# A change to a kernel

A Trainium2 kernel in Tile. Each change is traced through the code before it is run; then its result is given, and at the end why.

## The inputs

From the reference program:

~~~python
D_MODEL = 1024
BATCH = 1
SEQ = 512
DEPTH = 2
HEAD_DIM = 64
ROPE_THETA = 10000.0
RMS_EPS = 1e-6
N_BRANCH = 3
A_HEADS = 6
A_WIDTH = A_HEADS * HEAD_DIM
A_BLOCK = 256
A_TOPK = 3
A_QCHUNK = 32
B_HEADS = 6
B_WIDTH = B_HEADS * HEAD_DIM
B_KV_DIM = HEAD_DIM
B_TOPK = 256
B_IDX_HEADS = 4
B_IDX_DIM = HEAD_DIM
B_QCHUNK = 128
C_GROUPS = ((128, 1), (512, 4), (2048, 16))
C_SLOTS = 4
C_HEADS = C_SLOTS * len(C_GROUPS)
C_WIDTH = C_SLOTS * HEAD_DIM
C_BLOCK = 128
IN_SPLITS = (A_WIDTH, A_WIDTH, A_WIDTH, A_WIDTH,
             B_WIDTH, B_KV_DIM, B_KV_DIM, B_WIDTH, B_IDX_HEADS * B_IDX_DIM, B_IDX_DIM, B_IDX_HEADS,
             C_HEADS * HEAD_DIM, C_HEADS * HEAD_DIM, C_HEADS * HEAD_DIM, C_WIDTH,
             N_BRANCH * D_MODEL)
IN_WIDTH = sum(IN_SPLITS)
IN_OFFSETS = tuple(int(o) for o in np.cumsum(IN_SPLITS)[:-1])
kernel_name = 'hybrid_moba_dsa_dilated_gated'
_drawn_inputs = setup_inputs
def setup_inputs(seed: int = 0) -> dict:
    key = jax.random.key(seed)
    ks = jax.random.split(key, 8)
    x = jax.random.normal(ks[0], (BATCH, SEQ, D_MODEL), jnp.float32)
    norm_g = 1.0 + 0.02 * jax.random.normal(ks[1], (DEPTH, D_MODEL), jnp.float32)
    w_in = jax.random.normal(ks[2], (DEPTH, D_MODEL, IN_WIDTH), jnp.float32) * D_MODEL ** -0.5
    w_br_a = jax.random.normal(ks[3], (DEPTH, A_WIDTH, D_MODEL), jnp.float32) * A_WIDTH ** -0.5
    w_br_b = jax.random.normal(ks[4], (DEPTH, B_WIDTH, D_MODEL), jnp.float32) * B_WIDTH ** -0.5
    w_br_c = jax.random.normal(ks[5], (DEPTH, C_WIDTH, D_MODEL), jnp.float32) * C_WIDTH ** -0.5
    w_out = jax.random.normal(ks[6], (DEPTH, D_MODEL, D_MODEL), jnp.float32) * D_MODEL ** -0.5
    final_norm_g = 1.0 + 0.02 * jax.random.normal(ks[7], (D_MODEL,), jnp.float32)
    return {'x': x, 'norm_g': norm_g, 'w_in': w_in, 'w_br_a': w_br_a, 'w_br_b': w_br_b,
            'w_br_c': w_br_c, 'w_out': w_out, 'final_norm_g': final_norm_g}
def setup_inputs(seed=0):
    import zlib
    import numpy as np
    out = dict(_drawn_inputs(seed))
    spreads = {}
    factors = {'norm_g': 5.536, 'final_norm_g': 2.867}
    for name, (base, spread) in spreads.items():
        noise = np.random.default_rng([zlib.crc32(name.encode()), seed]).standard_normal(out[name].shape)
        drawn = base * np.exp(spread * noise) if base else spread * noise
        out[name] = jnp.asarray(drawn.astype(out[name].dtype))
    for name, factor in factors.items():
        out[name] = (out[name] * factor).astype(out[name].dtype)
    return out
~~~

## The kernel

This version passes the check below. Parts that the changes do not touch are left out, as marked.

~~~python
import heapq
from contextlib import ExitStack
import numpy as np
import concourse.bass as bass
import concourse.tile as tile
from concourse import mybir
from concourse._compat import with_exitstack
F32 = mybir.dt.float32
FR = mybir.dt.float32r
AF = mybir.ActivationFunctionType
ALU = mybir.AluOpType
AX = mybir.AxisListType
P = 128
T = 512
D = 1024
KD = 8
BIAS = (2.0, 2.0)
LAT = (0.13, 0.2)
WARM = 10
VRUNS = ((0, 0, 3), (1, 0, 3), (0, 3, 5), (1, 3, 5), (0, 5, 8), (1, 5, 8), (2, 0, 8), (3, 0, 8))
EARLY = 0.6
XPRI = (0, 0.3, 1.6, 4.3)
ORDER = "CV K I V Q D0 D1 A1 CW T C01 C00 gC gA gB A0 AB0 AB1 AB2 AA0 AA1 VR C1 C2 A2 AA2 B1 B0 MX B2"
DEPTH = 2
HD = 64
EPS = 1e-6
BIG = 1.0e37
FILL = -3.0e38
GONE = -3.4e38
TAKEN = -3.2e38
A_Q, A_K, A_V, A_G = 0, 384, 768, 1152
B_Q, B_K, B_V, B_G = 1536, 1920, 1984, 2048
I_Q, I_K, I_W = 2432, 2688, 2752
C_Q, C_K, C_V, C_G = 2756, 3524, 4292, 5060
M_G = 5316
class Buf:
    def __init__(self, tag, shape, dt, name):
        self.tag, self.shape, self.dt, self.name = tag, shape, dt, name
        self.t = None
        self.writers, self.readers = [], []
        self.uses = 0
        self.free_at = None
class Part:
    def __init__(self, buf, at, tok):
        self.buf, self.at, self.tok = buf, at, tok
    @property
    def t(self):
        return self.buf.t[:, self.at:self.at + 8]
class Op:
    __slots__ = ("eng", "ns", "fn", "bufs", "allocs", "deps", "ndeps", "succ", "pri", "lag", "idx", "start", "end", "ready", "name", "alt", "port")
class Plan:
    def __init__(self, slots):
        self.ops, self.slots, self.any_order = [], slots, ("u", "st")
    def add(self, eng, ns, fn, r=(), w=(), pri=0.0, lag=0.0, after=(), name="", alt=None, port=False):
        o = Op()
        o.alt = {eng: (ns, fn, 0.0)}
        if alt is not None:
            o.alt[alt[0]] = alt[1:]
        o.eng, o.ns, o.fn, o.pri, o.lag, o.idx, o.name = eng, ns, fn, pri, lag, len(self.ops), name
        o.allocs, o.succ, o.ready, o.port = [], [], 0.0, port
        deps = {}
        for b in r:
            for x in b.writers:
                deps[x.idx] = (x, False)
        for b in w:
            for x in b.readers:
                if x.idx not in deps:
                    deps[x.idx] = (x, False)
            for x in b.writers[-1:]:
                if x.idx not in deps:
                    deps[x.idx] = (x, x.eng == eng and len(x.alt) == 1 and alt is None)
            if not b.writers and b.tag is not None:
                o.allocs.append(b)
        for x in after:
            if x.idx not in deps:
                deps[x.idx] = (x, x.eng == eng)
        o.deps = list(deps.values())
        o.bufs = list({id(b): b for b in (*r, *w)}.values())
        for b in o.bufs:
            b.uses += 1
        for b in r:
            b.readers.append(o)
        for b in w:
            b.writers.append(o)
        o.ndeps = len(o.deps)
        for x, order in o.deps:
            x.succ.append((o, order))
        self.ops.append(o)
        return o
# ... lines 90 to 104 left out
        port = [0.0]
        def begin(e, o):
            s = max(clock[e], o.ready)
            return max(s, port[0]) if e == "pool" or (o.port and e == "dve") else s
# ... lines 109 to 166 left out
    def emit(self, pools, bufs):
        for o in self.order:
            for b in o.allocs:
                b.t = pools[b.tag].tile(b.shape, b.dt, name=b.name, tag=b.tag, bufs=bufs[b.tag])
            o.fn()
def n_mm(n, width):
    return n * max(0.417 * width + 13.3, 109.0)
def n_pair(n, width):
    return n / 2 * max(0.417 * width + 23.0, 111.0)
def n_dve(n, two=False):
    return 0.52 * n + 165 if two else 1.045 * n + 150
def n_act(n, fn=False):
    return 0.84 * n + (290 if fn else 165)
def n_pool(n):
    return 2.15 * n + 190
@with_exitstack
def hybrid_kernel(ctx: ExitStack, tc, x, norm_g, w_in, w_br_a, w_br_b, w_br_c, w_out, final_norm_g,
                  k_ident, k_cos, k_sin, k_tri, k_band, k_res, k_sel, out):
    nc = tc.nc
    SLOTS = {"u": 40, "pt": 4, "p": 4, "rt": 6, "z": 3, "ws": 4, "wh": 7, "wl": 7, "st": 8, "yt": 4, "mx": 3,
             "pp": 3, "sc": 2, "tp": 2, "pv": 1}
    plan = Plan(SLOTS)
    add = plan.add
    sb = ctx.enter_context(tc.tile_pool(name="sb", bufs=1))
    psum = ctx.enter_context(tc.tile_pool(name="psum", bufs=1, space=bass.MemoryType.PSUM))
    pools = {t: (psum if t in ("pp", "sc", "tp", "pv") else sb) for t in SLOTS}
    counter = [0]
    def buf(tag, shape, dt=F32, name="t"):
        counter[0] += 1
        return Buf(tag, shape, dt, f"{name}_{counter[0]}")
    def fixed(shape, dt, name):
        b = Buf(None, shape, dt, name)
        b.t = sb.tile(shape, dt, name=name, tag=name)
        return b
    def token(name):
        return Buf(None, None, None, name)
    ident = fixed([P, P], F32, "ident")
# ... lines 204 to 208 left out
    sel = fixed([P, 6, P], FR, "sel")
    scol = fixed([P, 1], F32, "scol")
    invd = fixed([P, 4], F32, "invd")
# ... lines 212 to 215 left out
    x1tok = [[token(f"x1_{t}{b}") for b in range(2)] for t in range(4)]
    xs = [[None, None] for _ in range(4)]
    h_hi = sb.tile([P, KD, T], FR, name="h_hi", tag="h_hi")
    h_lo = sb.tile([P, KD, T], FR, name="h_lo", tag="h_lo")
    hT = [[token(f"hT{t}_{n}") for n in range(4)] for t in range(4)]
    hall = [x_ for y_ in hT for x_ in y_]
    mixt = fixed([P, 96], F32, "mixt")
    stc = [None] + [fixed([P, 4, 8], F32, f"stc{g}") for g in (1, 2)]
    stat = lambda g, b, k, h: mixt.t[:, 8 * b + 4 * k + h:8 * b + 4 * k + h + 1] if g == 0 else stc[g].t[:, b, 4 * k + h:4 * k + h + 1]
    mtok = [token(f"mix{g}") for g in range(3)]
    sdram = [[tc.dram_tile([T, 8], F32, name=f"sd{l}{g}") for g in range(2)] for l in range(DEPTH)]
    sdtok = [[token(f"sd{l}{g}") for g in range(2)] for l in range(DEPTH)]
    stok = [[[token(f"stc{g}_{b}_{h}") for h in range(4)] for b in range(4)] for g in range(3)]
    fixed([P, 96], F32, "gap")
    def dma(dst, src, b, ns=100, lag=2000.0, r=(), pri=0.0, after=()):
        return add("sp", ns, lambda: nc.sync.dma_start(dst(), src()), r=r, w=[b], pri=pri, lag=lag, after=after)
    fills = []
    grow, half = buf("pt", [P, D], F32, "grow"), buf("rt", [P, T], F32, "half")
    def load_x(l, t, b, after):
        xb = xs[t][b] = buf("u", [P, T], F32, "x")
        src = x[0] if l == 0 else x1
        fn = lambda q: lambda: q.dma_start(xb.t, src[t * P:(t + 1) * P, b * T:(b + 1) * T])
        if l == 0 and t == 0 and b == 1 and not after:
            add("act", 60, fn(nc.scalar), w=[xb], pri=-9e5, lag=2600.0)
        else:
            add("sp", 950 if l == 0 else 700, fn(nc.sync), r=[x1tok[t][b]] if l else (), w=[xb],
                pri=-1e5 + XPRI[t] if t else -3e5, lag=2000.0, after=after)
    for t in range(4):
        for b in range(2):
            load_x(0, t, b, ())
        if t == 0:
            add("act", 60, lambda: nc.scalar.dma_start(grow.t[0:1, :], norm_g[0:1, :]), w=[grow], pri=-8e5, lag=3000.0)
            add("act", 60, lambda: nc.scalar.dma_start(ident.t, k_ident), w=[ident], pri=-7e5, lag=3200.0)
    for b, k in ((cos, k_cos), (sin, k_sin), (tri, k_tri), (band, k_band), (res, k_res)):
        dma(lambda b=b: b.t, lambda k=k: k, b, 300, pri=50)
    for g in range(3):
        s32 = buf("u", [P, 2, P], F32, "s32")
        add("pool", 300, lambda s32=s32: nc.gpsimd.memset(s32.t, 0.0), w=[s32], pri=50)
        for p0 in (4 * g, 32 + 4 * g):
            dma(lambda s32=s32, p0=p0: s32.t[p0:p0 + 4], lambda: k_sel[32:36], s32, 300, pri=50)
        add("act", n_act(256), lambda g=g, s32=s32: nc.scalar.copy(sel.t[:, 2 * g:2 * g + 2, :], s32.t), r=[s32], w=[sel], pri=50)
    add("pool", 100, lambda: nc.gpsimd.memset(scol.t[0:64], -0.125), w=[scol])
    add("pool", 100, lambda: nc.gpsimd.memset(scol.t[64:128], 1.0), w=[scol])
    add("pool", 100, lambda: nc.gpsimd.memset(invd.t, 1.0 / D), w=[invd])
    add("pool", 100, lambda: nc.gpsimd.memset(big.t, BIG), w=[big])
    idle = fixed([P, P], mybir.dt.bfloat16, "idle")
    add("pool", 250, lambda: nc.gpsimd.memset(idle.t, 0.0), w=[idle], pri=-5e5)
    warm = buf("pp", [P, T], F32, "warm")
    for _ in range(WARM):
        add("pe", 427, lambda: nc.tensor.matmul(warm.t, idle.t, idle.t[:, 0:1].to_broadcast([P, T]), start=True, stop=True), r=[idle], w=[warm], pri=-5e5, name="warm")
    bias_act = BIAS[0]
    def copy(n, dst, src, r, w, pri, name, two=False):
        add("act", n_act(n), lambda: nc.scalar.copy(dst(), src()), r=r, w=w, pri=pri, name=name,
            alt=("dve", n_dve(n, two), lambda: nc.vector.tensor_copy(dst(), src()), bias_act), port=two)
    def tt(n, dst, a, b, op, r, w, pri, name):
        bias_pool = BIAS[1] if pri > EARLY - 1e5 else 0.0
        add("pool", n_pool(n), lambda: nc.gpsimd.tensor_tensor(dst(), a(), b(), op), r=r, w=w, pri=pri, name=name,
            alt=("dve", n_dve(n), lambda: nc.vector.tensor_tensor(dst(), a(), b(), op), bias_pool), port=True)
    FILL_PRI = 1e6
    fill = [None, 0]
    att = [0]
    def apri():
        att[0] += 1
        return 1000.0 + att[0]
    def pe_fill(ns, fn, r, w, name):
        fill[1] += 1
        o = add("pe", ns, fn, r=r, w=w, pri=FILL_PRI + fill[1], after=[fill[0]] if fill[0] is not None else (), name=name)
        fill[0] = o
        fills.append(o)
        return o
    wcount = [0]
    def load_w(cols, kts, dram, turn=False):
        n = len(kts)
        tot = sum(c[1] for c in cols)
        s = buf("ws", [P, 2, 256], F32, "ws")
        wcount[0] += 1
        pri = wcount[0] - 1e5
# ... lines 293 to 298 left out
        hi = buf("wh", [P, 2, 256], FR, "whi")
# ... lines 300 to 309 left out
        return hi, lo
    def split(src_fn, src, hi_fn, hi, lo_fn, lo, n, pri, psum_src=False):
        copy(n, hi_fn, src_fn, [src], [hi], pri, "hi", not psum_src)
        if psum_src:
            add("dve", n_dve(n), lambda: nc.vector.tensor_tensor(lo_fn(), src_fn(), hi_fn().bitcast(F32), ALU.subtract),
                r=[src, hi] if hi is not lo else [src], w=[lo], pri=pri, name="lo")
        else:
            tt(n, lo_fn, src_fn, lambda: hi_fn().bitcast(F32), ALU.subtract, [src, hi], [lo], pri, "lo")
    def section(cols, dram, nk=KD, **kw):
        return [load_w(cols, list(range(k, min(k + 2, nk))), dram, **kw) for k in range(0, nk, 2)]
    def wide_section(cols, dram, tags=("u", "u"), last=None):
        tiles, tot = [], sum(c[1] for c in cols)
        for k in range(KD):
            if k == KD - 1:
                tags = last or tags
            s = buf("ws", [P, 1, T], F32, "ws")
            wcount[0] += 0.5
            pri = wcount[0] - 1e5
            at = 0
            for c0, cn in cols:
                dma(lambda s=s, at=at, cn=cn: s.t[:, 0, at:at + cn],
                    lambda c0=c0, cn=cn, k=k: dram[k * P:(k + 1) * P, c0:c0 + cn], s, max(100, cn * 2.0), pri=pri)
                at += cn
            hi, lo = buf(tags[0], [P, 1, T], FR, "whi"), buf(tags[1], [P, 1, T], FR, "wlo")
            f = lambda b: b.t[:, :, 0:tot]
            copy(tot, lambda hi=hi: f(hi), lambda s=s: f(s), [s], [hi], pri, "whi", True)
            tt(tot, lambda lo=lo: f(lo), lambda s=s: f(s), lambda hi=hi: f(hi).bitcast(F32), ALU.subtract, [s, hi], [lo], pri, "wlo")
            tiles.append((hi, lo))
        return tiles
    def t_block(sec, lhs, mov, toks, name, nk=KD, t0=0):
        ps = buf("pp", [P, T], F32, "pp")
        for q in range(len(sec)):
            hi, lo = sec[q]
            ks = [k for k in (2 * q, 2 * q + 1) if k < nk]
            def fn(hi=hi, lo=lo, ks=ks):
                o = ps.t[:, t0:]
                for k in ks:
                    a, b = (v[:, t0:] for v in mov(k))
                    nc.tensor.matmul(o, lhs(hi.t, k % 2), a, start=(k == 0), stop=False)
                    nc.tensor.matmul(o, lhs(hi.t, k % 2), b, start=False, stop=False)
                    nc.tensor.matmul(o, lhs(lo.t, k % 2), a, start=False, stop=(k == nk - 1))
            pe_fill(n_mm(3 * len(ks), T - t0), fn, [hi, lo, *toks], [ps], name)
        return ps
    def h_mov(k):
        return h_hi[:, k, :], h_lo[:, k, :]
    def n_block(sec, width, tokfn, toks, name, ps=None, qs=None):
        ps = buf("pp", [P, T], F32, "pp") if ps is None else ps
        n = KD // len(sec)
        for q in range(len(sec)) if qs is None else qs:
            hi, lo = sec[q]
            def fn(hi=hi, lo=lo, q=q):
                for kk in range(n):
                    k = n * q + kk
                    nc.tensor.matmul(ps.t[:, :width], tokfn(h_hi, k), hi.t[:, kk, :width], start=(k == 0), stop=False)
                    nc.tensor.matmul(ps.t[:, :width], tokfn(h_hi, k), lo.t[:, kk, :width], start=False, stop=False)
                    nc.tensor.matmul(ps.t[:, :width], tokfn(h_lo, k), hi.t[:, kk, :width], start=False, stop=(k == KD - 1))
            pe_fill(n_mm(3 * n, width), fn, [hi, lo, *toks], [ps], name)
        return ps
    def rope_group(l, cols, scale, perm, dests, name, t0=0):
        sec = section(cols, w_in[l], turn=True)
        X = t_block(sec, lambda w, k: w[:, k, 0:128], h_mov, hall, name + "x", t0=t0)
        Y = t_block(sec, lambda w, k: w[:, k, 128:256], h_mov, hall, name + "y", t0=t0)
        t = [buf("rt", [P, T], F32, "rt") for _ in range(4)]
        pri = -5e4 + fill[1]
        n = T - t0
        def mul(o, a, c):
            if scale is None:
                add("dve", n_dve(n), lambda: nc.vector.tensor_tensor(o.t[:, t0:], a.t[:, t0:], c.t[:, t0:], ALU.mult), r=[a, c], w=[o], pri=pri, name="rope")
            else:
                s = scale if isinstance(scale, float) else scol
                add("dve", n_dve(n), lambda: nc.vector.scalar_tensor_tensor(
                    o.t[:, t0:], a.t[:, t0:], s if isinstance(s, float) else s.t, c.t[:, t0:], op0=ALU.mult, op1=ALU.mult),
                    r=[a, c] + ([] if isinstance(s, float) else [s]), w=[o], pri=pri, name="rope")
# ... lines 383 to 400 left out
    def split_pair(z, name, pri=None, t0=0):
        hi, lo = buf("u", [P, T], FR, name + "h"), buf("u", [P, T], FR, name + "l")
        pri = -5e4 + fill[1] + 0.5 if pri is None else pri
        split(lambda: z.t[:, t0:], z, lambda: hi.t[:, t0:], hi, lambda: lo.t[:, t0:], lo, T - t0, pri)
        return hi, lo
    def split_heads(z, name, t0=0):
        out_ = []
        pri = -5e4 + fill[1] + 0.5
        n = T - t0
        for f in range(2):
            b = buf("u", [P, T], FR, name)
            r, o = slice(64 * f, 64 * f + 64), slice(64 - 64 * f, 128 - 64 * f)
            copy(n, lambda b=b, r=r: b.t[r, t0:], lambda r=r: z.t[r, t0:], [z], [b], pri, "hi", True)
            add("dve", n_dve(n), lambda b=b, r=r, o=o: nc.vector.tensor_tensor(b.t[o, t0:], z.t[r, t0:], b.t[r, t0:].bitcast(F32), ALU.subtract),
                r=[z], w=[b], pri=pri, name="lo", port=True)
            out_.append(b)
        return out_
# ... lines 418 to 433 left out
    def scores(qp, kp, i, N, koff, name):
        sc = [buf("sc", [P, T], F32, "sc") for _ in range(2)]
        pri = apri()
        def fn():
            for f in range(2):
                for n in range(2):
                    nc.tensor.matmul(sc[f].t[:, :N], qp[f].t[:, i * P:(i + 1) * P], kp[f][n].t[:, koff:koff + N],
                                     start=(n == 0), stop=(n == 1))
        add("pe", n_mm(4, N), fn, r=[*qp, *kp[0], *kp[1]], w=sc, pri=pri, name=name)
        return sc, pri
    def soft(sc, N, mask_fn, mask, nm_fn, s_fn, st, pri):
        p = buf("p", [P, T], F32, "p")
        add("dve", n_dve(N) + 85, lambda: nc.vector.tensor_tensor_reduce(
            p.t[:, :N], sc.t[:, :N], mask_fn(), 1.0, 3.0e38, ALU.add, ALU.min, nm_fn()), r=[sc, mask], w=[p, st], pri=pri, name="mask")
        add("act", n_act(N, True) + 190, lambda: nc.scalar.activation(
            p.t[:, :N], p.t[:, :N], AF.Exp, bias=nm_fn(), scale=-1.0, accum_out=s_fn()), r=[p, st], w=[p, st], pri=pri, name="exp")
        return p
    def guard(sc, st, pri):
        junk = buf("yt", [P, 256], F32, "gj")
        add("act", n_act(256) + 190, lambda: nc.scalar.activation(junk.t, sc.t[:, 0:256], AF.Copy, scale=1.0 / 32, accum_out=st.t[:, 3:4]),
            r=[sc], w=[junk, st], pri=pri, name="gate")
        add("dve", 80, lambda: nc.vector.tensor_scalar(st.t[:, 4:5], st.t[:, 3:4], 0.0, 0.0, op0=ALU.mult, op1=ALU.not_equal),
            r=[st], w=[st], pri=pri, name="tiny")
        add("dve", n_dve(256), lambda: nc.vector.copy_predicated(
            sc.t[:, 0:256], st.t[:, 4:5].bitcast(mybir.dt.uint32).to_broadcast([P, 256]), big.t.to_broadcast([P, 256])),
            r=[sc, st, big], w=[sc], pri=pri, name="guard")
    def y_out(pv, view, n, gate, rows_cols, yh, yl, pri):
        tmp, y = buf("yt", [P, 256], F32, "tmp"), buf("yt", [P, 256], F32, "y")
        for f in range(2):
            r = slice(64 * f, 64 * f + 64)
            copy(n, lambda r=r: tmp.t[r, :n], lambda f=f: view(f, 64), [pv], [tmp], pri, "ycopy")
        for f in range(2):
            r = slice(64 * f, 64 * f + 64)
            add("dve", n_dve(n), lambda f=f, r=r: nc.vector.tensor_tensor(y.t[r, :n], view(f, 0), tmp.t[r, :n], ALU.add),
                r=[pv, tmp], w=[y], pri=pri, name="yadd")
        tt(n, lambda: y.t[:, :n], lambda: y.t[:, :n], lambda: gate.t[:, rows_cols], ALU.mult, [y, gate], [y], pri, "ygate")
        split(lambda: y.t[:, :n], y, lambda: yh.t[:, rows_cols], yh, lambda: yl.t[:, rows_cols], yl, n, pri)
    def attend(kind, l, pr, q, k, V, gates, masks):
        yh, yl = buf("u", [P, T], FR, "yh"), buf("u", [P, T], FR, "yl")
        for half in range(2):
# ... lines 474 to 478 left out
            for i in (2 * half, 2 * half + 1):
                N = (i + 1) * P
# ... lines 481 to 498 left out
                    def ft(p=p, tp=tp, i=i):
                        for j in range(i + 1):
                            nc.tensor.transpose(tp.t[:, j, :], p.t[:, j * P:(j + 1) * P], ident.t)
# ... lines 502 to 513 left out
            if kind == "A":
                for f in range(2):
                    h = 2 * pr + f
                    def fv(f=f, h=h, half=half, pv=pv, pth=pth, ptl=ptl):
                        js = range(2 * half + 2)
                        for j in js:
                            c0 = P if j == 2 * half + 1 else 0
                            vt = V[j][0].t[:, h, :] if h < 4 else V[j][1].t[:, h - 4, :]
                            for n, b in enumerate((pth[f], ptl[f])):
                                nc.tensor.matmul(pv.t[:, f * 256 + c0:f * 256 + 256], vt, b.t[:, j, c0:256],
                                                 start=(j == 0 and n == 0), stop=(j == js[-1] and n == 1))
                    add("pe", n_mm(4 * half + 4, 256), fv, r=[pth[f], ptl[f]] + [V[j][0 if h < 4 else 1] for j in range(2 * half + 2)],
                        w=[pv], pri=pri, name="pvA")
                view = lambda f, r0, pv=pv: pv.t[r0:r0 + 64, f * 256:(f + 1) * 256]
            else:
                for ii in range(2):
                    i = 2 * half + ii
                    def fv(i=i, ii=ii, pv=pv, pth=pth, ptl=ptl):
                        for j in range(i + 1):
                            for n, b in enumerate((pth[ii], ptl[ii])):
                                nc.tensor.matmul(pv.t[:, ii * 256:ii * 256 + 256], V[j][1].t[:, 2, :], b.t[:, j, :],
                                                 start=(j == 0 and n == 0), stop=(j == i and n == 1))
                    add("pe", n_mm(2 * i + 2, 256), fv, r=[pth[ii], ptl[ii]] + [V[j][1] for j in range(i + 1)], w=[pv], pri=pri, name="pvB")
                view = lambda f, r0, pv=pv: pv.t[r0:r0 + 64, :].rearrange("p (i f c) -> p i f c", i=2, f=2)[:, :, f, :]
            y_out(pv, view, 256, gates[pr], slice(half * 256, half * 256 + 256), yh, yl, pri)
        return yh, yl
    sq, stats = [None] * 4, [None]
    def square(t, s4, pri, n, wide=False):
        if s4 == 0:
            if t == 0:
                stats[0] = buf("pv", [P, 32], F32, "sq")
                add("dve", 80, lambda b=stats[0]: nc.vector.memset(b.t, 0.0), w=[stats[0]], pri=-5e5, after=() if wide else plan.ops[-1:])
            sq[t] = Part(stats[0], 8 * t, token(f"sq{t}"))
        st, junk = sq[t], buf("p" if n == T else "yt", [P, n], F32, "junk")
        xb, c = xs[t][s4 // 2], slice(s4 % 2 * 256, s4 % 2 * 256 + n)
        on_act = (n_act(n) + 190, lambda: nc.scalar.activation(junk.t, xb.t[:, c], AF.Square, accum_out=st.t[:, s4:s4 + 1]))
        on_dve = (n_dve(n) + 85, lambda: nc.vector.tensor_tensor_reduce(
            junk.t, xb.t[:, c], xb.t[:, c], 1.0, 0.0, ALU.mult, ALU.add, st.t[:, s4:s4 + 1]))
        if not wide:
            add("act", *on_act, r=[xb, st.buf, st.tok], w=[junk], pri=pri, name="sq", alt=("dve", *on_dve, 0.0), port=True)
        elif t == s4 == 0:
            add("dve", *on_dve, r=[xb, st.buf, st.tok], w=[junk], pri=pri, name="sq", port=True)
        else:
            add("act", *on_act, r=[xb, st.buf, st.tok], w=[junk], pri=pri, name="sq", alt=("dve", *on_dve, 0.5) if t else None, port=True)
    def load_g(src, to_psum=False):
        g = [buf("u", [P, T], F32, "gb") for _ in range(2)]
        for b in range(2):
            dma(lambda b=b: g[b].t, lambda b=b: src[:, b * T:(b + 1) * T].to_broadcast([P, T]), g[b], 725, pri=-2e5, after=fills[-30:-29])
        o = [buf("sc", [P, T], F32, "gp") for _ in range(2)] if to_psum else g
        for b in range(2):
            add("act", n_act(T), lambda b=b: nc.scalar.activation(o[b].t, g[b].t, AF.Copy, scale=-0.5), r=[g[b]], w=[o[b]], pri=-2e5, name="gb")
        return o
    def keep_warm(n, after):
        for _ in range(n):
            w_ = buf("pp", [P, T], F32, "warm")
            add("pe", 218, lambda w_=w_: nc.tensor.matmul(w_.t, idle.t, idle.t[:, 0:1].to_broadcast([P, T]), start=True, stop=True), r=[idle], w=[w_],
                pri=-3.5e5, after=after, name="warm")
    def first_g():
        add("pool", 100, lambda: nc.gpsimd.memset(half.t[0:1, 0:P], -0.5), w=[half], pri=-5e5)
        g = [buf("sc", [P, T], F32, "gp") for _ in range(2)]
        for b in range(2):
            add("pe", 870, lambda b=b: nc.tensor.matmul(g[b].t, half.t[0:1, 0:P], grow.t[0:1, b * T:(b + 1) * T], start=True, stop=True),
                r=[half, grow], w=[g[b]], pri=-4e5, name="gb")
        keep_warm(4, plan.ops[-1:])
        return g
    def norm_tile(t, gb, pri, port=True):
        h = buf("pt", [P, D], F32, "h")
        st = rstd(sq[t], pri)
        for b in range(2):
            c = slice(512 * b, 512 * b + 512)
            add("dve", n_dve(512), lambda c=c, xb=xs[t][b], gb=gb[b]: nc.vector.scalar_tensor_tensor(
                h.t[:, c], xb.t, st.t[:, 1:2], gb.t, op0=ALU.mult, op1=ALU.mult), r=[xs[t][b], st, gb[b]], w=[h], pri=pri, name="hn")
            tp = buf("tp", [P, 4, P], F32, "tpn")
            def ft(b=b, tp=tp):
                for j in range(4):
                    nc.tensor.transpose(tp.t[:, j, :], h.t[:, (4 * b + j) * P:(4 * b + j + 1) * P], ident.t)
            add("pe", n_mm(4, P), ft, r=[h, ident], w=[tp], pri=pri, name="hT")
            if not port and t == 0:
                keep_warm(4, plan.ops[-1:])
            split(lambda tp=tp: tp.t, tp, lambda b=b: h_hi[:, 4 * b:4 * b + 4, t * P:(t + 1) * P], hT[t][2 * b],
                  lambda b=b: h_lo[:, 4 * b:4 * b + 4, t * P:(t + 1) * P], hT[t][2 * b + 1], T, pri, True)
    def preload(after, pri):
        b = buf("st", [P, 8], F32, "pre")
        add("act", 1300, lambda: nc.scalar.activation(b.t[:, 0:1], invd.t[:, 0:1], AF.Sqrt), r=[invd], w=[b], pri=pri, after=after, name="preload")
    def rstd(st, pri):
        c = lambda n: st.t[:, n:n + 1]
        stt = nc.vector.scalar_tensor_tensor
        r = buf("st", [P, 8], F32, "rstd")
        def tiny(fn, reads=(), w=None):
            add("dve", 120, fn, r=[st.buf, *reads], w=[st.tok if w is None else w], pri=pri, name="tiny")
        tiny(lambda: nc.vector.tensor_tensor_reduce(st.t[:, 0:4], st.t[:, 0:4], invd.t, 1.0, EPS, ALU.mult, ALU.add, c(4)), [invd])
        add("act", 250, lambda: nc.scalar.activation(c(5), c(4), AF.Sqrt), r=[st.buf], w=[st.tok], pri=pri, name="sqrt")
        tiny(lambda: nc.vector.reciprocal(r.t[:, 0:1], c(5)), [st.tok], r)
        tiny(lambda: stt(c(6), c(4), r.t[:, 0:1], r.t[:, 0:1], op0=ALU.mult, op1=ALU.mult), [r])
        tiny(lambda: stt(r.t[:, 1:2], c(6), -3.0, r.t[:, 0:1], op0=ALU.add, op1=ALU.mult), [st.tok], r)
        return r
    tanhs, gfin = [], []
    preload((), -4e5)
    def layer(l):
        gb = load_g(norm_g[l:l + 1, :], True) if l else first_g()
        for t in range(4):
            norm_tile(t, gb, -2e5 + 10 * t, l > 0)
        tokf = lambda t: (lambda h, k: h[:, k, t * P:(t + 1) * P])
        V, iws, R = [], [], {}
        def values():
            sec = wide_section([(A_V, 384), (B_V, 64), (I_W, 4)], w_in[l])
            pss = [buf("pp", [P, T], F32, "pp") for _ in range(4)]
            for t, q0, q1 in VRUNS:
                for q in range(q0, q1):
                    n_block(sec, 452, tokf(t), hT[t][2 * (q // 4):2 * (q // 4) + 2], "vA", pss[t], (q,))
# ... lines 624 to 635 left out
        def index_qk():
            zi = [buf("z", [P, T], F32, "zi") for _ in range(2)]
            rope_group(l, [(I_Q, 256)], 1.0 / 16, 1, [(0, 2, [(zi[0], 0)]), (2, 2, [(zi[1], 0)])], "iq", P)
            iq = [split_heads(z, "iq", P) for z in zi]
            R["iq"] = iq
        def keys_b():
            zb, zk, zn = (buf("z", [P, T], F32, n) for n in ("zb", "zk", "zn"))
            rope_group(l, [(B_Q + 256, 192), (I_K, 64)], "scol", 1,
                       [(0, 2, [(zb, 0)]), (2, 1, [(zk, 0), (zk, 64)]), (3, 1, [(zn, 0), (zn, 64)])], "bk")
            bq2, bk, ik = split_heads(zb, "bq"), split_pair(zk, "bk"), split_pair(zn, "ik")
            R.update(bq2=bq2, bk=bk, ik=ik)
        def topk():
# ... lines 648 to 650 left out
            for i in (3, 2, 1):
                N = (i + 1) * P
# ... lines 653 to 670 left out
            for rnd in range(16):
                for i in (3, 2, 1):
                    N = (i + 1) * P
# ... lines 674 to 676 left out
            for i in (3, 2, 1):
                N = (i + 1) * P
# ... lines 679 to 681 left out
        def queries_b():
            zq = [buf("z", [P, T], F32, "zq") for _ in range(2)]
            rope_group(l, [(B_Q, 256)], -0.125, 1, [(0, 2, [(zq[0], 0)]), (2, 2, [(zq[1], 0)])], "bq")
            bq = [split_heads(z, "bq") for z in zq] + [R["bq2"]]
            R["bq"] = bq
        def twice(zs, h0=0):
            return [(h0 + n, 1, [(z, 0), (z, 64)]) for n, z in enumerate(zs)]
        R.update(aq=[None] * 3, ak=[None] * 3, yA=[None] * 3, yB=[None] * 3)
        def qk_a(p):
            zq = [buf("z", [P, T], F32, "zq") for _ in range(3)]
            rope_group(l, [(A_Q + p * P, P), (A_K + p * P, P)], "scol", 1, [(0, 2, [(zq[0], 0)])] + twice(zq[1:], 2), "aqk")
            R["aq"][p] = split_heads(zq[0], "aq")
            R["ak"][p] = [split_pair(z, "ak") for z in zq[1:]]
# ... lines 695 to 697 left out
            def gates(s):
                sec = section([(M_G + n * D + s * 256, 256)], w_in[l])
                for j in range(2):
                    ps = t_block(sec, lambda w, k, j=j: w[:, k, j * P:(j + 1) * P], h_mov, hall, "mg")
                    t = ths[2 * s + j] = buf("rt", [P, T], F32, "th")
                    add("act", n_act(T), lambda ps=ps, t=t: nc.scalar.activation(t.t, ps.t, AF.Tanh, scale=0.5), r=[ps], w=[t], pri=-5e4 + fill[1], name="tanh")
                    tanhs.append(plan.ops[-1])
# ... lines 705 to 727 left out
        U = {}
        V0 = []
        def c_qk(g, perm):
            sc_ = []
            for c, s in ((C_Q, -0.125), (C_K, None)):
                z = [buf("u", [P, T], F32, "zc") for _ in range(2)]
                rope_group(l, [(c + g * 256, 256)], s, perm, [(0, 2, [(z[0], 0)]), (2, 2, [(z[1], 0)])], "c")
                sc_.append(z)
            return sc_
        c0 = [None] * 2
        U0 = [None] * 2
        def c_qk0(p):
            z = [buf("z", [P, T], F32, "zc") for _ in range(3)]
            rope_group(l, [(C_Q + p * P, P), (C_K + p * P, P)], "scol", 1, [(0, 2, [(z[0], 0)])] + twice(z[1:], 2), "c")
            c0[p] = split_heads(z[0], "cq"), [split_pair(b, "ck") for b in z[1:]]
        def c_values0():
            sec = section([(C_V, 256)], w_in[l])
            for t in range(4):
                ps = n_block(sec, 256, tokf(t), hT[t], "vC")
                v0 = buf("u", [P, 4, P], FR, "vc0")
                V0.append(v0)
                pri = -5e4 + fill[1]
                split(lambda ps=ps: ps.t[:, :256].rearrange("p (h c) -> p h c", h=4), ps,
                      lambda v0=v0: v0.t[:, :, 0:64], v0, lambda v0=v0: v0.t[:, :, 64:128], v0, 256, pri, True)
        def c_group0(pr):
            us, (q, k) = U0, c0[pr]
            if True:
                pth = [buf("pt", [P, 8, P], FR, "pth") for _ in range(2)]
                ptl = [buf("pt", [P, 8, P], FR, "ptl") for _ in range(2)]
                for i in range(4):
                    nb = 2 if i else 1
                    N = nb * P
# ... lines 760 to 769 left out
                        def ft(p=p, tp=tp, nb=nb):
                            for j in range(nb):
                                nc.tensor.transpose(tp.t[:, j, :], p.t[:, j * P:(j + 1) * P], ident.t)
# ... lines 773 to 782 left out
                    def fv(f=f, h=h, pv=pv, pth=pth, ptl=ptl):
                        for j in (0, 2, 1, 3):
                            c1 = min(T, (j + 2) * P)
                            n_ = (c1 - j * P) // P
                            for n, b in enumerate((pth[f], ptl[f])):
                                nc.tensor.matmul(pv.t[:, j * P:c1], V0[j].t[:, h, :], b.t[:, 2 * j:2 * j + n_, :],
                                                 start=(j == 0 and n == 0), stop=(j == 3 and n == 1))
# ... lines 790 to 795 left out
        VR = []
        def c_values():
            sec = wide_section([(C_V + 256, 512)], w_in[l])
            pss = [buf("pp", [P, T], F32, "pp") for _ in range(4)]
            for t, q0, q1 in VRUNS:
                for q in range(q0, q1):
                    n_block(sec, 512, tokf(t), hT[t][2 * (q // 4):2 * (q // 4) + 2], "vC", pss[t], (q,))
                if q1 < KD:
                    continue
                ps, vn = pss[t], buf("u", [P, T], F32, "vn")
                pri = -5e4 + fill[1]
                copy(T, lambda vn=vn: vn.t, lambda ps=ps: ps.t, [ps], [vn], pri, "vcopy")
                dma(lambda t=t: vdram[l][t * P:(t + 1) * P, :], lambda vn=vn: vn.t, vdtok[l][t], 650, r=[vn], pri=pri)
        def load_values():
            VR.extend(buf("u", [P, T], F32, "vr") for _ in range(4))
            for r in range(4):
                dma(lambda r=r: VR[r].t, lambda r=r: vdram[l].rearrange("(n r) c -> r n c", r=4)[r], VR[r], 650, r=vdtok[l], pri=-4e4, after=fills[-1:])
        def c_group(g):
# ... lines 814 to 816 left out
            for pr in range(2):
                sc = [buf("sc", [P, T], F32, "sc") for _ in range(2)]
                pri = apri()
                def fs(pr=pr, sc=sc):
                    for b in range(4):
                        for f in range(2):
                            r = slice(64 * f, 64 * f + 64)
                            nc.tensor.matmul(sc[f].t[:, b * P:(b + 1) * P], q[pr].t[r, b * P:(b + 1) * P], k[pr].t[r, b * P:(b + 1) * P],
                                             start=True, stop=True)
# ... lines 826 to 847 left out
                    def ft(p=p, tp=tp):
                        for j in range(4):
                            nc.tensor.transpose(tp.t[:, j, :], p.t[:, j * P:(j + 1) * P], ident.t)
# ... lines 851 to 854 left out
                pri = apri()
                def fv(pr=pr, pts=pts, pv=pv):
                    for b in range(4):
                        for f in range(2):
                            h = 2 * pr + f
                            nc.tensor.matmul(pv.t[64 * f:64 * f + 64, b * P:(b + 1) * P], VR[b].t[:, (g - 1) * 256 + h * 64:(g - 1) * 256 + (h + 1) * 64],
                                             pts[f].t[:, b, :], start=True, stop=True)
# ... lines 862 to 868 left out
        def unperm(a, g, natural):
            d = 4 if g else 1
            if natural:
                return a.rearrange("p (n r) -> p r n", r=d)
            return a.rearrange("p (r n) -> p r n", r=d)
        def c_mix(gC):
# ... lines 875 to 877 left out
            E, Z, C = (buf("mx", [P, 48], F32, n) for n in ("me", "mz", "mc"))
# ... lines 879 to 884 left out
            add("dve", n, lambda: vt(v(Z, 1), nm(0, 1), nm(1, 2), ALU.min), r=[*every, *(x_ for y_ in stok[0] for x_ in y_)], w=[Z], pri=pri, port=True)
            add("dve", n, lambda: vt(v(Z, 1), v(Z, 1), nm(2, 3), ALU.min), r=[*every, Z, *(x_ for y_ in stok[0] for x_ in y_)], w=[Z], pri=pri, port=True)
            add("dve", n, lambda: vt(v(E), nm(0, 3), allg(Z), ALU.subtract), r=[*every, Z, *(x_ for y_ in stok[0] for x_ in y_)], w=[E], pri=pri, port=True)
            add("act", n_act(48, True), lambda: nc.scalar.activation(E.t, E.t, AF.Exp, scale=-1.0), r=[E], w=[E], pri=pri)
            add("dve", n, lambda: vt(v(C), v(E), M4[:, :, :, 1, :], ALU.mult), r=[*every, E, *(x_ for y_ in stok[0] for x_ in y_)], w=[C], pri=pri, port=True)
            add("dve", n, lambda: vt(one(Z), C.t[:, 0:16].rearrange("p (i h) -> p i h", i=4), C.t[:, 16:32].rearrange("p (i h) -> p i h", i=4), ALU.add), r=[C], w=[Z], pri=pri, port=True)
            add("dve", n, lambda: vt(one(Z), one(Z), C.t[:, 32:48].rearrange("p (i h) -> p i h", i=4), ALU.add), r=[C, Z], w=[Z], pri=pri, port=True)
            add("dve", 250, lambda: nc.vector.reciprocal(Z.t[:, 0:16], Z.t[:, 0:16]), r=[Z], w=[Z], pri=pri)
            add("dve", n, lambda: vt(C.t.rearrange("p (i g h) -> p g i h", g=3, i=4), v(E), allg(Z), ALU.mult), r=[E, Z], w=[C], pri=pri, port=True)
            tp = buf("tp", [P, 4, P], F32, "tpm")
            def ft():
                for i in range(4):
                    nc.tensor.transpose(tp.t[0:12, i, :], C.t[:, 12 * i:12 * i + 12], ident.t)
            add("pe", n_mm(4, P), ft, r=[C, ident], w=[tp], pri=pri, name="mixT")
            rw = buf("u", [P, T], FR, "rw")
            add("pool", n_pool(T) / 2, lambda: nc.gpsimd.memset(rw.t[0:64].bitcast(F32), 0.0), w=[rw], pri=pri, after=plan.ops[-1:])
            split(lambda: tp.t[0:12].rearrange("p b n -> p (b n)"), tp, lambda: rw.t[0:12], rw, lambda: rw.t[32:44], rw, T, pri, True)
            ys = []
            for pr in range(2):
                acc = None
                for g in range(3):
                    pri = apri()
                    bc = buf("sc", [P, T], F32, "bc")
                    def fb(pr=pr, g=g, bc=bc):
                        nc.tensor.matmul(bc.t, sel.t[0:64, 2 * g + pr, :], rw.t[0:64], start=True, stop=True)
                    add("pe", n_mm(1, T), fb, r=[rw, sel], w=[bc], pri=pri, name="bc")
                    u = U[g][pr]
                    add("dve", n_dve(T), lambda u=u, bc=bc: vt(u.t, u.t, bc.t, ALU.mult), r=[u, bc], w=[u], pri=pri)
                    if acc is None:
                        acc = u
                    else:
                        tt(T, lambda acc=acc: acc.t, lambda acc=acc: acc.t, lambda u=u: u.t, ALU.add, [u, acc], [acc], pri, "cadd")
                tt(T, lambda acc=acc: acc.t, lambda acc=acc: acc.t, lambda pr=pr: gC[pr].t, ALU.mult, [acc, gC[pr]], [acc], pri, "cgate")
                yh, yl = buf("u", [P, T], FR, "yh"), buf("u", [P, T], FR, "yl")
                split(lambda acc=acc: acc.t, acc, lambda yh=yh: yh.t, yh, lambda yl=yl: yl.t, yl, T, pri)
# ... lines 920 to 942 left out
        def residual(t, ps, c0, n):
            b = c0 // T
            o, xb = slice(c0 % T, c0 % T + n), xs[t][b]
            add("dve", n_dve(n), lambda: nc.vector.scalar_tensor_tensor(
                xb.t[:, o], ps.t[:, :n], 0.25, xb.t[:, o], op0=ALU.mult, op1=ALU.add), r=[ps, xb], w=[xb], pri=-3e5, name="resid")
            square(t, c0 // 256, -3e5, n)
            if l + 1 == DEPTH:
                tt(n, lambda: xb.t[:, o], lambda: xb.t[:, o], lambda: gfin[b].t[:, o], ALU.mult,
                   [xb, gfin[b]], [xb], -1e4 if c0 < 768 else -2.9e5, "xg")
            elif c0 + n == (b + 1) * T:
                add("sp", 700, lambda: nc.sync.dma_start(x1[t * P:(t + 1) * P, b * T:(b + 1) * T], xb.t),
                    r=[xb], w=[x1tok[t][b]], lag=2000.0, pri=0)
        def out_block(ps, t, k, hi, lo, kk, n):
            (mh, ml), c = merged[k], slice(t * P, (t + 1) * P)
            def fn():
                nc.tensor.matmul(ps.t[:, :n], mh.t[:, c], hi.t[:, kk, :n], start=(k == 0), stop=False)
                nc.tensor.matmul(ps.t[:, :n], mh.t[:, c], lo.t[:, kk, :n], start=False, stop=False)
                nc.tensor.matmul(ps.t[:, :n], ml.t[:, c], hi.t[:, kk, :n], start=False, stop=(k == KD - 1))
            pe_fill(n_mm(3, n), fn, [hi, lo, *merged[k]], [ps], "wout")
# ... lines 962 to 980 left out
        st = rstd(sq[t], -3e5)
# ... lines 982 to 988 left out
    hybrid_kernel.plan = plan
    ctx.enter_context(tc.manual_schedule())
    plan.emit(pools, SLOTS)
_INS = ["x", "norm_g", "w_in", "w_br_a", "w_br_b", "w_br_c", "w_out", "final_norm_g"]
def _constants():
# ... lines 994 to 1003 left out
    sel = np.zeros((P, 2, P), f)
    for h in range(4):
        sel[32 + h, h // 2, (h % 2) * 64:(h % 2) * 64 + 64] = 1.0
    return {"ident": np.eye(P, dtype=f), "cos": np.tile(cos, (4, 1)), "sin": np.tile(sin, (4, 1)),
            "tri": tri, "band": band, "res": res, "sel": sel}
def kernel(**inputs):
# ... lines 1010 to 1013 left out
    def give(name, a):
        a = np.ascontiguousarray(a)
        arrays[f"in_{name}_dram"] = a
        args.append(nc.dram_tensor(f"in_{name}_dram", a.shape, mybir.dt.from_np(a.dtype), kind="ExternalInput").ap())
# ... lines 1018 to 1021 left out
    args.append(nc.dram_tensor("out_0_dram", (1, T, D), F32, kind="ExternalOutput").ap())
# ... lines 1023 to 1027 left out
~~~

## The check

Each version is built for the chip and then run in the instruction-level simulator with its race detector on. The run must end, and the outputs must be finite and agree with the reference within bounds. A version can fail by a data race, a semaphore race, a deadlock, NaN or inf, wrong values, a read of memory that it has not written, or a refusal by the build. The simulator fills memory that was never written with NaN and refuses most reads of bytes that still belong to an earlier tile. Tile gives a tile its slot at its first write; tiles of one tag take their slots in the order in which the code first writes them, while other ready work may be reordered; a deadlock over slots is found when the kernel is built.

## Change 1, to the kernel above

~~~diff
--- before.py
+++ after.py
@@ -16,10 +16,10 @@
 KD = 8
 BIAS = (2.0, 2.0)
 LAT = (0.13, 0.2)
-WARM = 10
-VRUNS = ((0, 0, 3), (1, 0, 3), (0, 3, 5), (1, 3, 5), (0, 5, 8), (1, 5, 8), (2, 0, 8), (3, 0, 8))
-EARLY = 0.6
-XPRI = (0, 0.3, 1.6, 4.3)
+WARM = 18
+VRUNS = ((0, 0, 5), (1, 0, 5), (0, 5, 8), (1, 5, 8), (2, 0, 8), (3, 0, 8))
+EARLY = 0.0
+XPRI = (0, 0.6, 2.8, 4.4)
 ORDER = "CV K I V Q D0 D1 A1 CW T C01 C00 gC gA gB A0 AB0 AB1 AB2 AA0 AA1 VR C1 C2 A2 AA2 B1 B0 MX B2"
 DEPTH = 2
 HD = 64
@@ -230,22 +230,22 @@
     def dma(dst, src, b, ns=100, lag=2000.0, r=(), pri=0.0, after=()):
         return add("sp", ns, lambda: nc.sync.dma_start(dst(), src()), r=r, w=[b], pri=pri, lag=lag, after=after)
     fills = []
-    grow, half = buf("pt", [P, D], F32, "grow"), buf("rt", [P, T], F32, "half")
+    grow = [buf("rt", [P, T], F32, "grow") for _ in range(2)]
     def load_x(l, t, b, after):
         xb = xs[t][b] = buf("u", [P, T], F32, "x")
         src = x[0] if l == 0 else x1
         fn = lambda q: lambda: q.dma_start(xb.t, src[t * P:(t + 1) * P, b * T:(b + 1) * T])
-        if l == 0 and t == 0 and b == 1 and not after:
-            add("act", 60, fn(nc.scalar), w=[xb], pri=-9e5, lag=2600.0)
-        else:
-            add("sp", 950 if l == 0 else 700, fn(nc.sync), r=[x1tok[t][b]] if l else (), w=[xb],
-                pri=-1e5 + XPRI[t] if t else -3e5, lag=2000.0, after=after)
+        add("sp", 950 if l == 0 else 700, fn(nc.sync), r=[x1tok[t][b]] if l else (), w=[xb],
+            pri=-1e5 + XPRI[t] if t else -3e5, lag=2000.0, after=after)
     for t in range(4):
         for b in range(2):
             load_x(0, t, b, ())
         if t == 0:
-            add("act", 60, lambda: nc.scalar.dma_start(grow.t[0:1, :], norm_g[0:1, :]), w=[grow], pri=-8e5, lag=3000.0)
-            add("act", 60, lambda: nc.scalar.dma_start(ident.t, k_ident), w=[ident], pri=-7e5, lag=3200.0)
+            for b in range(2):
+                add("dve", 550, lambda b=b: nc.vector.memset(grow[b].t, 0.0), w=[grow[b]], pri=-9e5)
+                add("act", 60, lambda b=b: nc.scalar.dma_start(grow[b].t[0:P:32, :], norm_g[0:1, b * T:(b + 1) * T].to_broadcast([4, T])),
+                    r=[grow[b]], w=[grow[b]], pri=-8e5, lag=2600.0)
+            add("act", 60, lambda: nc.scalar.dma_start(ident.t, k_ident), w=[ident], pri=-7e5, lag=3600.0, after=plan.ops[-1:])
     for b, k in ((cos, k_cos), (sin, k_sin), (tri, k_tri), (band, k_band), (res, k_res)):
         dma(lambda b=b: b.t, lambda k=k: k, b, 300, pri=50)
     for g in range(3):
@@ -256,13 +256,13 @@
         add("act", n_act(256), lambda g=g, s32=s32: nc.scalar.copy(sel.t[:, 2 * g:2 * g + 2, :], s32.t), r=[s32], w=[sel], pri=50)
     add("pool", 100, lambda: nc.gpsimd.memset(scol.t[0:64], -0.125), w=[scol])
     add("pool", 100, lambda: nc.gpsimd.memset(scol.t[64:128], 1.0), w=[scol])
-    add("pool", 100, lambda: nc.gpsimd.memset(invd.t, 1.0 / D), w=[invd])
+    add("pool", 100, lambda: nc.gpsimd.memset(invd.t, -4.0 / D), w=[invd])
     add("pool", 100, lambda: nc.gpsimd.memset(big.t, BIG), w=[big])
     idle = fixed([P, P], mybir.dt.bfloat16, "idle")
     add("pool", 250, lambda: nc.gpsimd.memset(idle.t, 0.0), w=[idle], pri=-5e5)
     warm = buf("pp", [P, T], F32, "warm")
-    for _ in range(WARM):
-        add("pe", 427, lambda: nc.tensor.matmul(warm.t, idle.t, idle.t[:, 0:1].to_broadcast([P, T]), start=True, stop=True), r=[idle], w=[warm], pri=-5e5, name="warm")
+    for n in range(WARM):
+        add("pe", 427 if n < 8 else 217, lambda: nc.tensor.matmul(warm.t, idle.t, idle.t[:, 0:1].to_broadcast([P, T]), start=True, stop=True), r=[idle], w=[warm], pri=-5e5, name="warm")
     bias_act = BIAS[0]
     def copy(n, dst, src, r, w, pri, name, two=False):
         add("act", n_act(n), lambda: nc.scalar.copy(dst(), src()), r=r, w=w, pri=pri, name=name,
@@ -332,7 +332,7 @@
                 at += cn
             hi, lo = buf(tags[0], [P, 1, T], FR, "whi"), buf(tags[1], [P, 1, T], FR, "wlo")
             f = lambda b: b.t[:, :, 0:tot]
-            copy(tot, lambda hi=hi: f(hi), lambda s=s: f(s), [s], [hi], pri, "whi", True)
+            copy(tot, lambda hi=hi: f(hi), lambda s=s: f(s), [s, go], [hi], pri, "whi", True)
             tt(tot, lambda lo=lo: f(lo), lambda s=s: f(s), lambda hi=hi: f(hi).bitcast(F32), ALU.subtract, [s, hi], [lo], pri, "wlo")
             tiles.append((hi, lo))
         return tiles
@@ -537,7 +537,7 @@
                 view = lambda f, r0, pv=pv: pv.t[r0:r0 + 64, :].rearrange("p (i f c) -> p i f c", i=2, f=2)[:, :, f, :]
             y_out(pv, view, 256, gates[pr], slice(half * 256, half * 256 + 256), yh, yl, pri)
         return yh, yl
-    sq, stats = [None] * 4, [None]
+    sq, stats, go = [None] * 4, [None], token("go")
     def square(t, s4, pri, n, wide=False):
         if s4 == 0:
             if t == 0:
@@ -559,29 +559,28 @@
         g = [buf("u", [P, T], F32, "gb") for _ in range(2)]
         for b in range(2):
             dma(lambda b=b: g[b].t, lambda b=b: src[:, b * T:(b + 1) * T].to_broadcast([P, T]), g[b], 725, pri=-2e5, after=fills[-30:-29])
-        o = [buf("sc", [P, T], F32, "gp") for _ in range(2)] if to_psum else g
+        if not to_psum:
+            return g
+        o = [buf("sc", [P, T], F32, "gp") for _ in range(2)]
         for b in range(2):
-            add("act", n_act(T), lambda b=b: nc.scalar.activation(o[b].t, g[b].t, AF.Copy, scale=-0.5), r=[g[b]], w=[o[b]], pri=-2e5, name="gb")
+            add("act", n_act(T), lambda b=b: nc.scalar.copy(o[b].t, g[b].t), r=[g[b]], w=[o[b]], pri=-2e5, name="gb")
         return o
     def keep_warm(n, after):
         for _ in range(n):
             w_ = buf("pp", [P, T], F32, "warm")
             add("pe", 218, lambda w_=w_: nc.tensor.matmul(w_.t, idle.t, idle.t[:, 0:1].to_broadcast([P, T]), start=True, stop=True), r=[idle], w=[w_],
                 pri=-3.5e5, after=after, name="warm")
-    def first_g():
-        add("pool", 100, lambda: nc.gpsimd.memset(half.t[0:1, 0:P], -0.5), w=[half], pri=-5e5)
-        g = [buf("sc", [P, T], F32, "gp") for _ in range(2)]
-        for b in range(2):
-            add("pe", 870, lambda b=b: nc.tensor.matmul(g[b].t, half.t[0:1, 0:P], grow.t[0:1, b * T:(b + 1) * T], start=True, stop=True),
-                r=[half, grow], w=[g[b]], pri=-4e5, name="gb")
-        keep_warm(4, plan.ops[-1:])
-        return g
+    def spread_g(b, g, after):
+        add("dve", n_dve(T), lambda: nc.vector.stream_shuffle(g.t, grow[b].t, [0] * 32), r=[grow[b]], w=[g],
+            pri=-2e5 - 1, after=after, name="gb")
     def norm_tile(t, gb, pri, port=True):
         h = buf("pt", [P, D], F32, "h")
         st = rstd(sq[t], pri)
         for b in range(2):
             c = slice(512 * b, 512 * b + 512)
-            add("dve", n_dve(512), lambda c=c, xb=xs[t][b], gb=gb[b]: nc.vector.scalar_tensor_tensor(
+            if not port and t == 0:
+                spread_g(b, gb[b], [hn] if b else ())
+            hn = add("dve", n_dve(512), lambda c=c, xb=xs[t][b], gb=gb[b]: nc.vector.scalar_tensor_tensor(
                 h.t[:, c], xb.t, st.t[:, 1:2], gb.t, op0=ALU.mult, op1=ALU.mult), r=[xs[t][b], st, gb[b]], w=[h], pri=pri, name="hn")
             tp = buf("tp", [P, 4, P], F32, "tpn")
             def ft(b=b, tp=tp):
@@ -594,23 +593,23 @@
                   lambda b=b: h_lo[:, 4 * b:4 * b + 4, t * P:(t + 1) * P], hT[t][2 * b + 1], T, pri, True)
     def preload(after, pri):
         b = buf("st", [P, 8], F32, "pre")
-        add("act", 1300, lambda: nc.scalar.activation(b.t[:, 0:1], invd.t[:, 0:1], AF.Sqrt), r=[invd], w=[b], pri=pri, after=after, name="preload")
+        add("act", 1300, lambda: nc.scalar.activation(b.t[:, 0:1], invd.t[:, 0:1], AF.Sqrt, scale=-1.0), r=[invd], w=[b], pri=pri, after=after, name="preload")
     def rstd(st, pri):
         c = lambda n: st.t[:, n:n + 1]
         stt = nc.vector.scalar_tensor_tensor
         r = buf("st", [P, 8], F32, "rstd")
         def tiny(fn, reads=(), w=None):
             add("dve", 120, fn, r=[st.buf, *reads], w=[st.tok if w is None else w], pri=pri, name="tiny")
-        tiny(lambda: nc.vector.tensor_tensor_reduce(st.t[:, 0:4], st.t[:, 0:4], invd.t, 1.0, EPS, ALU.mult, ALU.add, c(4)), [invd])
-        add("act", 250, lambda: nc.scalar.activation(c(5), c(4), AF.Sqrt), r=[st.buf], w=[st.tok], pri=pri, name="sqrt")
+        tiny(lambda: nc.vector.tensor_tensor_reduce(st.t[:, 0:4], st.t[:, 0:4], invd.t, 1.0, -4.0 * EPS, ALU.mult, ALU.add, c(4)), [invd])
+        add("act", 250, lambda: nc.scalar.activation(c(5), c(4), AF.Sqrt, scale=-1.0), r=[st.buf], w=[st.tok, go] if not go.writers else [st.tok], pri=pri, name="sqrt")
         tiny(lambda: nc.vector.reciprocal(r.t[:, 0:1], c(5)), [st.tok], r)
         tiny(lambda: stt(c(6), c(4), r.t[:, 0:1], r.t[:, 0:1], op0=ALU.mult, op1=ALU.mult), [r])
-        tiny(lambda: stt(r.t[:, 1:2], c(6), -3.0, r.t[:, 0:1], op0=ALU.add, op1=ALU.mult), [st.tok], r)
+        tiny(lambda: stt(r.t[:, 1:2], c(6), 3.0, r.t[:, 0:1], op0=ALU.add, op1=ALU.mult), [st.tok], r)
         return r
     tanhs, gfin = [], []
     preload((), -4e5)
     def layer(l):
-        gb = load_g(norm_g[l:l + 1, :], True) if l else first_g()
+        gb = load_g(norm_g[l:l + 1, :], True) if l else [buf("sc", [P, T], F32, "gp") for _ in range(2)]
         for t in range(4):
             norm_tile(t, gb, -2e5 + 10 * t, l > 0)
         tokf = lambda t: (lambda h, k: h[:, k, t * P:(t + 1) * P])
@@ -897,7 +896,7 @@
                     nc.tensor.transpose(tp.t[0:12, i, :], C.t[:, 12 * i:12 * i + 12], ident.t)
             add("pe", n_mm(4, P), ft, r=[C, ident], w=[tp], pri=pri, name="mixT")
             rw = buf("u", [P, T], FR, "rw")
-            add("pool", n_pool(T) / 2, lambda: nc.gpsimd.memset(rw.t[0:64].bitcast(F32), 0.0), w=[rw], pri=pri, after=plan.ops[-1:])
+            add("pool", n_pool(T) / 2, lambda: nc.gpsimd.memset(rw.t.bitcast(F32), 0.0), w=[rw], pri=pri, after=plan.ops[-1:])
             split(lambda: tp.t[0:12].rearrange("p b n -> p (b n)"), tp, lambda: rw.t[0:12], rw, lambda: rw.t[32:44], rw, T, pri, True)
             ys = []
             for pr in range(2):
@@ -906,7 +905,7 @@
                     pri = apri()
                     bc = buf("sc", [P, T], F32, "bc")
                     def fb(pr=pr, g=g, bc=bc):
-                        nc.tensor.matmul(bc.t, sel.t[0:64, 2 * g + pr, :], rw.t[0:64], start=True, stop=True)
+                        nc.tensor.matmul(bc.t, sel.t[:, 2 * g + pr, :], rw.t, start=True, stop=True)
                     add("pe", n_mm(1, T), fb, r=[rw, sel], w=[bc], pri=pri, name="bc")
                     u = U[g][pr]
                     add("dve", n_dve(T), lambda u=u, bc=bc: vt(u.t, u.t, bc.t, ALU.mult), r=[u, bc], w=[u], pri=pri)
~~~

### Trace

1. The hunks, in order.
- Constants: `WARM` 18, `VRUNS` six runs, `EARLY`, `XPRI` priorities.
- `grow` becomes two "rt" tiles [128, 512] fp32; `half` goes; the load of `xs[0][1]` moves from ACT to SP.
- Each `grow[b]`: DVE memset, then an ACT DMA into `[0:P:32, :]`; the `ident` DMA gets `after`.
- `invd` becomes -4/D.
- Warm loop: cost estimates, eight more matmuls into `warm` ("pp").
- `wide_section`: "whi" copy reads token `go`.
- `go` is defined.
- `load_g`: the -0.5 scale goes; the SBUF form returns `g` unscaled.
- `first_g` is replaced by `spread_g`, a `stream_shuffle` from `grow[b]` into a PSUM "sc" tile.
- `preload`, `rstd`: signs and constants; the first sqrt writes `go`.
- `layer`: layer 0 makes two empty "sc" tiles.
- `c_mix`: `rw` memset and `bc` matmul widen from 64 to 128 partitions.

2. Is the normalised value unchanged? Let m = mean(x²) + EPS. Before: c4 = m, r0 = 1/sqrt(m), c6 = c4·r0·r0 ≈ 1, r1 = (c6 − 3)·r0 ≈ −2/sqrt(m), and the gain carried −0.5, giving g/sqrt(m). After: `invd` = −4/D with initial value `-4.0 * EPS` gives c4 = −4m. `Sqrt, scale=-1.0` gives c5 = 2·sqrt(m), r0 = 1/(2·sqrt(m)), c6 = −4m/(4m) = −1, r1 = (−1 + 3)·r0 = 1/sqrt(m). As a Newton step: with r0 = (1+e)/(2·sqrt(m)), c6 + 3 = 2 − 2e − e², and the product is (1 − 1.5e²…)/sqrt(m), so the first-order error still cancels. r1 now has positive sign and unit factor, so every gain must be unscaled.

3. Are all gains unscaled? Layer 1: `nc.scalar.copy(o[b].t, g[b].t)`, no scale. Layer 0: the shuffle copies raw `norm_g[0]`. Final norm: `gfin` is read in `residual` as `gfin[b].t[:, o]` by `tt`, which may go to GpSimd, so it is the SBUF form; `if not to_psum: return g` drops the −0.5 there too, matching `st = rstd(sq[t], -3e5)`. The lines that fill `gfin` and apply that `st` are left out. All three printed paths agree with step 2.

4. Sqrt arguments: `preload` takes −(−4/1024) = 0.0039, positive. In `rstd` the sums of squares are non-negative, so −c4 ≥ 4e-6 and the reciprocal is finite. `invd` has no other printed reader.

5. With `first_g`'s operations gone, is `grow[b]` written before the shuffle? The memset covers all 128 × 512 elements. The DMA has `r=[grow[b]], w=[grow[b]]`, so the plan places it after the memset; `spread_g` has `r=[grow[b]]` and depends on both writers. `plan.emit` emits in plan order, and Tile draws the semaphores from the tile accesses: memset, DMA write, shuffle read. The shuffle's input `grow[b].t` spans all partitions, and the memset is what leaves none unwritten.

6. Is the DMA pattern legal? Destination `[0:P:32, :]` names partitions 0, 32, 64, 96 through dim 0. The Trainium skill, DMA: Bandwidth & Descriptors, warns of partition steps in a non-leading dim and of repeated destination elements, and allows a repeating source. Here the step is in the leading dim, each element is named once, and only the source repeats: `to_broadcast([4, T])`, 4 × 512 on both sides, fp32 to fp32, no cast on the ACT queue. The one-row step rule for dim 0 is stated for compute engines; the shuffle itself uses an unstepped operand. Whether the builder takes a leading step of 32 is not decided by a printed line and stays a risk.

7. Does the shuffle give the right tile? The mask `[0] * 32` has one entry per lane of a 32-partition group. The Trainium skill, VectorE: DVE Perf Modes, describes shuffle as a 32-way permute and lists it with PSUM operands at 1×. Each group takes its lane 0, that is partitions 0, 32, 64, 96, exactly the four the DMA wrote. So all 128 partitions of `gb[b]` hold `norm_g[0, 512b:512b+512]`. The output is fp32, 2048 bytes a partition, one bank, a 4-byte write. Were partition 0 read for every group, the result would be the same.

8. Order inside `norm_tile(0, gb, …, False)`. b = 0: `spread_g(0, gb[0], ())` is added, then `hn` reads `gb[0]`, whose writers list now holds the shuffle. b = 1: `[hn]` is the b = 0 operation, already bound; shuffle 1 follows it, then the second `hn`. For t = 1, 2, 3 the writers exist. `hn` has one PSUM tensor input (`gb`), with `xb` and the scalar `r` in SBUF. DVE neighbours of shuffle 0 are the `tiny` operations on the "pv" statistics, another bank; among its same-engine hazards, memset to shuffle and shuffle to `hn` are tile accesses that Tile orders.

9. Slots. "sc" has 2; `gb[0]`, `gb[1]` take both at the shuffles (`o.allocs` on first write) and free them after `hn` of t = 3. Those `hn` need `xs`, "st", "pt", and nothing from attention. "rt" has 6: two go to `grow` at the start, released after the shuffles; the first `rope_group` wants four and needs `hall` first, which comes after both shuffles. "pt" loses one user. Pool sizes depend on `SLOTS` and the largest shapes, neither changed.

10. Can `go` close a cycle? Its one writer is the sqrt of layer 0, t = 0, added in `norm_tile` before `values` or `c_values` call `wide_section`; the name is bound before `layer` runs. That sqrt needs `sq[0]`, hence `xs[0][0]`, `xs[0][1]` on SP at priority −3e5, ahead of weight loads near −1e5. Those loads hold "ws" slots while the copies stall, but the sqrt chain uses no "ws". Later sqrts see `go.writers` non-empty and add no write. `go.tag` is None, so no slot. It only delays the copies. The scheduler body is left out.

11. The moved x load: `add("sp", …, w=[xb])` for t = 0, b = 1 keeps the same bytes; `square` reads it through `r=[xb, …]`. The removed block held a memset of `half`, two matmuls and `keep_warm(4)`; their only consumer was `gb`, now served by step 8.

12. `VRUNS`. t = 0: q 0–4, then 5–7; t = 1 likewise; t = 2, 3: q 0–7. With eight tiles n = 1, k = q; `start=(k == 0)` falls in the first run, `stop` at k = 7. `if q1 < KD: continue` skips the runs ending at 5. q = 4 reads `hT[t][2:4]`, correct for k ≥ 4. Four `pss` share three "pp" banks: pss[0] and pss[1] open, pss[0] closes and is copied out before pss[3] first writes. Groups sit in separate banks.

13. The wider `bc` matmul. Is `sel` written on partitions 64–127? `s32` is memset whole and `nc.scalar.copy(sel.t[:, 2g:2g+2, :], s32.t)` copies all 128 partitions for g = 0, 1, 2; non-zero rows reach at most 32 + 8 + 3 = 43. `rw` is now zeroed on all partitions, then rows 0:12 and 32:44 are written; `fb` reads `rw` after all its writers. The added rows contribute 0 × 0. Both operands are float32r, K = 128, output 512 columns.

14. Warm matmuls: eighteen self-contained `start=True, stop=True` writes of zeros to one bank by TensorE, no reader. `EARLY` shifts only the Pool or DVE choice in `tt`, whose two forms compute the same.

15. Weighing. The algebra, the written bytes, the slots and the accumulation groups all closed on printed lines. Open risks are a refusal of the stepped DMA destination or of the shuffle into PSUM. The riskiest new access is the shuffle's read of `grow[b].t`, closed by `nc.vector.memset(grow[b].t, 0.0)` and the DMA into `[0:P:32, :]`. The version is expected to pass.

Verdict before the run: it passes the check (chance of passing: 80 in 100).

### Result

The version passed the check.

## Why change 1 passed

A near version read memory that it had not written, or went out of bounds:

~~~text
RuntimeError: Attempt to read data for sbuf tensor grow_1_90 (id: 22) accessed memory that's partially uninitialized
~~~

From that version to this one (the hunks that bear on the fault; 2 others are left out):

~~~diff
--- before.py
+++ after.py
@@ -231,5 +231,5 @@
         return add("sp", ns, lambda: nc.sync.dma_start(dst(), src()), r=r, w=[b], pri=pri, lag=lag, after=after)
     fills = []
-    grow = buf("pt", [P, D], F32, "grow")
+    grow = [buf("rt", [P, T], F32, "grow") for _ in range(2)]
     def load_x(l, t, b, after):
         xb = xs[t][b] = buf("u", [P, T], F32, "x")
@@ -242,5 +242,8 @@
             load_x(0, t, b, ())
         if t == 0:
-            add("act", 60, lambda: nc.scalar.dma_start(grow.t[0:P:32, :], norm_g[0:1, :].to_broadcast([4, D])), w=[grow], pri=-8e5, lag=2600.0)
+            for b in range(2):
+                add("dve", 550, lambda b=b: nc.vector.memset(grow[b].t, 0.0), w=[grow[b]], pri=-9e5)
+                add("act", 60, lambda b=b: nc.scalar.dma_start(grow[b].t[0:P:32, :], norm_g[0:1, b * T:(b + 1) * T].to_broadcast([4, T])),
+                    r=[grow[b]], w=[grow[b]], pri=-8e5, lag=2600.0)
             add("act", 60, lambda: nc.scalar.dma_start(ident.t, k_ident), w=[ident], pri=-7e5, lag=3600.0, after=plan.ops[-1:])
     for b, k in ((cos, k_cos), (sin, k_sin), (tri, k_tri), (band, k_band), (res, k_res)):
@@ -568,10 +571,7 @@
             add("pe", 218, lambda w_=w_: nc.tensor.matmul(w_.t, idle.t, idle.t[:, 0:1].to_broadcast([P, T]), start=True, stop=True), r=[idle], w=[w_],
                 pri=-3.5e5, after=after, name="warm")
-    def first_g():
-        g = [buf("sc", [P, T], F32, "gp") for _ in range(2)]
-        for b in range(2):
-            add("dve", n_dve(T), lambda b=b: nc.vector.stream_shuffle(g[b].t, grow.t[:, b * T:(b + 1) * T], [0] * 32),
-                r=[grow], w=[g[b]], pri=-2e5 - 1 + 2 * b, name="gb")
-        return g
+    def spread_g(b, g, after):
+        add("dve", n_dve(T), lambda: nc.vector.stream_shuffle(g.t, grow[b].t, [0] * 32), r=[grow[b]], w=[g],
+            pri=-2e5 - 1, after=after, name="gb")
     def norm_tile(t, gb, pri, port=True):
         h = buf("pt", [P, D], F32, "h")
~~~

The weakest place was the read of `grow[b].t` by `nc.vector.stream_shuffle(g.t, grow[b].t, [0] * 32)`. The operand spans 128 partitions, while the DMA into `grow[b].t[0:P:32, :]` writes four: 0, 32, 64 and 96. `nc.vector.memset(grow[b].t, 0.0)` fills the other 124. The DMA's `r=[grow[b]], w=[grow[b]]` places it after the memset in the plan, so the zeros do not replace the gains, and `spread_g` depends on both writers.

The near version had the same stepped DMA and a shuffle over `grow.t[:, b * T:(b + 1) * T]`, with no memset. Its message names `grow_1_90` as "partially uninitialized". It names no instruction; the shuffle is likely the one, being the only printed reader. The deciding rule comes from the check and that message: an operand that `stream_shuffle` reads must be written over its whole access pattern, even where the mask selects only written partitions. Harm on a chip from the near version is not shown (not run).

The values hold because the rescaling is consistent. `invd` at `-4.0 / D` gives c6 = −1, and (−1 + 3)/(2·sqrt(m)) = 1/sqrt(m), so the gains lose their −0.5 in both `load_g` forms and in the shuffle.

The trace in hindsight. Step 5 decided it, naming the memset as what leaves no partition of the shuffle's input unwritten; step 15 ranked that read riskiest, and the near version failed on that tensor. The result settles, for the build and simulator only, that the DMA destination stepping 32 partitions and the shuffle into PSUM are accepted (steps 6, 7, 15), and that the final norm agrees (step 3). Steps 3, 10 and 12 rested partly on left-out lines (`gfin`, the scheduler, `values`). Step 8's DVE neighbours were a guess at the schedule, and step 5 assumed Tile's ordering under `tc.manual_schedule()`.

To carry over. When a broadcast by matmul from one row is replaced by a `stream_shuffle` over a tile that a DMA fills on stepped partitions, compare the partitions the shuffle's operand spans with those written. Check that a fill covers the rest and is ordered before the DMA.
